# A change to a kernel

A Trainium2 kernel in raw Bass. Each change is traced through the code before it is run; then its result is given, and at the end why.

## The inputs

From the reference program:

~~~python
D_MODEL = 1024
BATCH = 1
SEQ = 512
DEPTH = 2
DEC_BATCH = 8
DEC_SEQ = 16
PAST_LEN = 1024
CHUNK = 64
Q_BLOCK = 128
N_A_LAYERS = max(1, DEPTH // 2)
N_B_LAYERS = DEPTH - N_A_LAYERS
DH_A = 64
H_A = D_MODEL // (2 * DH_A)
DV_A = 2 * DH_A
H_B = 16
DH_B = D_MODEL // H_B
D_FF = ((8 * D_MODEL + 3 * 256 - 1) // (3 * 256)) * 256
ROPE_THETA = 10000.0
EPS = 1e-6
kernel_name = 'yoco_diffattn_stickbreaking_stream_step'
_drawn_inputs = setup_inputs
def setup_inputs(seed: int = 0) -> dict:
    key = jax.random.key(seed)
    ks = jax.random.split(key, 20)
    def nrm(k, shape, scale=1.0):
        return jax.random.normal(k, shape, jnp.float32) * scale
    qkv_cols = 2 * H_A * 2 * DH_A + H_A * DV_A
    return {
        'x_prompt': nrm(ks[0], (BATCH, SEQ, D_MODEL)),
        'x_sample': nrm(ks[1], (DEC_BATCH, DEC_SEQ, D_MODEL)),
        'cache_k_a': nrm(ks[2], (N_A_LAYERS, DEC_BATCH, PAST_LEN, H_A, 2, DH_A)),
        'cache_v_a': nrm(ks[3], (N_A_LAYERS, DEC_BATCH, PAST_LEN, H_A, DV_A)),
        'cache_k_s': nrm(ks[4], (DEC_BATCH, PAST_LEN, H_B, DH_B)),
        'cache_v_s': nrm(ks[5], (DEC_BATCH, PAST_LEN, H_B, DH_B)),
        'norm_mix_g': 1.0 + nrm(ks[6], (DEPTH, D_MODEL), 0.02),
        'norm_ffn_g': 1.0 + nrm(ks[7], (DEPTH, D_MODEL), 0.02),
        'w_qkv_a': nrm(ks[8], (N_A_LAYERS, D_MODEL, qkv_cols), D_MODEL ** -0.5),
        'q_norm_g_a': 1.0 + nrm(ks[9], (N_A_LAYERS, DH_A), 0.02),
        'k_norm_g_a': 1.0 + nrm(ks[10], (N_A_LAYERS, DH_A), 0.02),
        'lambda_a': nrm(ks[11], (N_A_LAYERS, 4, DH_A), 0.1),
        'subln_g_a': 1.0 + nrm(ks[12], (N_A_LAYERS, DV_A), 0.02),
        'w_o_a': nrm(ks[13], (N_A_LAYERS, H_A * DV_A, D_MODEL), (H_A * DV_A) ** -0.5),
        'kv_norm_g': 1.0 + nrm(ks[14], (D_MODEL,), 0.02),
        'w_kv_s': nrm(ks[15], (D_MODEL, 2 * H_B * DH_B), D_MODEL ** -0.5),
        'w_q_b': nrm(ks[16], (N_B_LAYERS, D_MODEL, H_B * DH_B), D_MODEL ** -0.5),
        'w_o_b': nrm(ks[17], (N_B_LAYERS, H_B * DH_B, D_MODEL), (H_B * DH_B) ** -0.5),
        'w_gate_up': nrm(ks[18], (DEPTH, D_MODEL, 2 * D_FF), D_MODEL ** -0.5),
        'w_down': nrm(ks[19], (DEPTH, D_FF, D_MODEL), D_FF ** -0.5),
    }
def setup_inputs(seed=0):
    import zlib
    import numpy as np
    out = dict(_drawn_inputs(seed))
    spreads = {}
    factors = {'norm_ffn_g': 3.348,
     'q_norm_g_a': 3.154,
     'subln_g_a': 4.008,
     'kv_norm_g': 8.28,
     'cache_k_s': 4.686}
    for name, (base, spread) in spreads.items():
        noise = np.random.default_rng([zlib.crc32(name.encode()), seed]).standard_normal(out[name].shape)
        drawn = base * np.exp(spread * noise) if base else spread * noise
        out[name] = __import__('jax').numpy.asarray(drawn.astype(out[name].dtype))
    for name, factor in factors.items():
        out[name] = (out[name] * factor).astype(out[name].dtype)
    return out
~~~

## The kernel

This version passes the check below. Parts that the changes do not touch are left out, as marked.

~~~python
from contextlib import ExitStack
import numpy as np
import concourse.bass as bass
from concourse import mybir
F32 = mybir.dt.float32
F32R = mybir.dt.float32r
BF16 = mybir.dt.bfloat16
ALU = mybir.AluOpType
ACT = mybir.ActivationFunctionType
AX = mybir.AxisListType
P = 128
D = 1024
KT = D // P
SEQ, DEC_B, DEC_T, PAST = 512, 8, 16, 1024
# ... lines 15 to 21 left out
G = 2
KEYS = PAST + DEC_T
N_PAIRS = DEC_B * G
# ... lines 25 to 33 left out
S_G, S_SUB, S_QK, S_LAM, S_N = np.cumsum([0, 5 * KT, 1, 2 * DH, 4 * DH]).tolist()
# ... lines 35 to 42 left out
def program(nc, a_x, a_w, a_ka, a_va, a_ks, a_vs, a_masks, a_const, a_small, o_y, o_ka, o_va, o_ks, o_vs):
    with ExitStack() as ctx:
        def sem(name):
            return ctx.enter_context(nc.semaphore(name))
        def sb(stack, name, shape, dt=F32):
            return stack.enter_context(nc.sbuf_tensor(name, shape, dt))
        xT = sb(ctx, "xT", [P, KT, TOK])
        w_raw = sb(ctx, "w_raw", [P, 2, KT, UC])
        const = sb(ctx, "const", [P, C_N])
# ... lines 52 to 54 left out
        small = sb(ctx, "small", [P, S_N])
        ones = sb(ctx, "ones", [P, P])
        st = sb(ctx, "st", [P, 96 + 2 * DH])
        rows = sb(ctx, "rows", [P, 2, TOK])
        ident = const[:, C_ID:C_ID + P]
        lam = st[:, 0:1]
# ... lines 61 to 70 left out
            h_hi = sb(s, "h_hi", [P, KT, TOK], F32R)
# ... lines 72 to 96 left out
            sb(s, "pad_qkv", [P, 2 * KT * SEQ + TT * D])
            swn = sb(s, "swn", [P, G, P])
            swt0 = sb(s, "swt0", [P, KT * P])
            osb = sb(s, "osb", [P, G, P])
        with ExitStack() as s:
            sb(s, "pad_wa", [P, 4096 + KT * TOK + 4 * KT * UC + 2052])
            sub_lo = sb(s, "sub_lo", [P, SEQ], F32R)
            sb(s, "pad_sub", [P, 68])
            pp1_a = sb(s, "pp1_a", [P, 2, SEQ])
            sb(s, "pad_p", [P, 128])
            pw1_a = sb(s, "pw1_a", [P, 2, SEQ + 4])
            sb(s, "pad_sp", [P, 304])
            sp_a = sb(s, "sp_a", [P, PAST + P])
            sub_hi = sb(s, "sub_hi", [P, SEQ], F32R)
        with ExitStack() as s:
            up = sb(s, "up", [P, 2, TOK])
            p5 = sb(s, "p5", [P, 2, HALF])
            sb(s, "pad_up", [P, 128])
            sg = sb(s, "sg", [P, 2, TOK])
# ... lines 116 to 144 left out
        ps = ctx.enter_context(nc.psum_tensor("ps", [P, 8, 512], F32))
        def sems(prefix, names):
            return {n: sem(f"{prefix}_{n}") for n in names.split()}
        loaded = sems("in", "const masks small w0 w1 w2 tile0 tile2 x0 x1 x2 x3 raw0 raw1")
        piece = sems("first", "hi lo")
# ... lines 150 to 156 stand in the diff
        def layer(f):
            for c, n in enumerate(CHUNKS):
                yield from ((f"g{f}{c}", n, 0, 7), (f"d{f}{c}", 4, 2, 1))
# ... lines 160 to 175 left out
        def split_hi(act, ph, j, s, free=None):
            u = j + units[ph][0]
            if isinstance(u, int) and u >= UNITS:
                return
            raw_ready(act, ph, j, s)
            if free is not None:
                act.wait_ge(*free)
            elif not (isinstance(u, int) and u < 2):
                act.wait_ge(mm, tiles_before(ph, j - 1))
            nc.scalar.activation(w_hi[s][:, :, :], w_raw[:, s, :, :], ACT.Copy).then_inc(hi_done, 1)
        def split_hi_half(act, ph, h):
            raw_ready(act, ph, 0, 0)
            k = slice(h * KT // 2, (h + 1) * KT // 2)
            ins = nc.scalar.activation(w_hi[0][:, k, :], w_raw[:, 0, k, :], ACT.Copy)
            if h == 1:
                ins.then_inc(hi_done, 1)
# ... lines 192 to 210 left out
        def mm3(out, s_hi, s_lo, m_hi, m_lo, first, last):
            nc.tensor.matmul(out, s_hi, m_hi, start=first, stop=False, skip_group_check=True)
            nc.tensor.matmul(out, s_hi, m_lo, start=False, stop=False, skip_group_check=True)
            return nc.tensor.matmul(out, s_lo, m_hi, start=False, stop=last, skip_group_check=True)
        norm = sems("norm", "sq sum hi lo ms ln rstd cms cols")
        total, rstd_row, rstd_col = rows[:, 0, :], rows[:, 1, :], st[:, 64:64 + TT]
        class Norm:
# ... lines 218 to 223 left out
            def g(self, t, gain=None):
                c = S_G + (self.gain if gain is None else gain) * KT + t
                return small[:, c:c + 1]
# ... lines 227 to 246 left out
            def pe(self, pe, bank):
                pe.wait_ge(*self.summed)
                if self.cols:
                    for t in range(TT):
                        last = nc.tensor.matmul(ps[:, bank + 2, t:t + 1], total[:, t * P:(t + 1) * P], ones[:, 0:1],
                                                start=True, stop=True, skip_group_check=True)
                    last.then_inc(norm["cms"], 1)
                if self.rows:
                    for h in range(2):
                        last = nc.tensor.matmul(ps[:, bank + h, 0:HALF], ones[:, :],
# ... lines 257 to 271 left out
        mix = sems("mix", "f d s hi lo sq sum")
# ... lines 273 to 373 left out
        def token_evac(act, ph, m, dst, ev, before=None):
# ... lines 375 to 493 left out
        def residual_act(act, ph, after, hook, free=None):
# ... lines 495 to 502 left out
        def residual_dve(dve, ph, after, hook, ch=None, last_halves=False, x_back=None):
# ... lines 504 to 549 left out
        ff = sems("ff", "t p1 p5 u2 u3 g0 c12 c21 c22 g1 silu gu hi lo")
# ... lines 551 to 615 left out
        def gu_unit(pe, g, j, v, nm=None):
# ... lines 617 to 625 left out
            def product(i, pairs):
                (w1, w0), (m1, m0) = (s_hi[i], s_lo[i]), combos(i)
                for p in pairs:
                    if nm is not None:
                        pe.wait_ge(*nm.split(i, p))
                    for a, (w, m) in enumerate(((w1, m1), (w1, m0), (w0, m1))):
                        last = nc.tensor.matmul(ps[:, bank[i], 0:HALF], w[:, p, :], m[:, p, :],
                                                start=(i < 3 and p == 0 and a == 0), stop=(p == 3 and a == 2),
                                                skip_group_check=True)
# ... lines 635 to 889 left out
        landing = sems("ring", "r0 r1 r2 r3 r4 r5 r6 r7 r8 r9 nz")
        class Attention:
            def __init__(self, layer, ka, va):
# ... lines 893 to 896 left out
                self.s = sems("t" + layer, "kused vused "
# ... lines 898 to 931 left out
            def last_used(self, name):
                kind, n, h = [x for x in cache_order if self.place[x] == name][-1]
                return self.s[kind + "used"], 2 * n + h + 1
# ... lines 935 to 974 left out
            def pe_ps(self, k):
# ... lines 976 to 984 left out
                for c in range(2):
                    d = slice(c * DH, (c + 1) * DH)
                    nc.tensor.matmul(ps[:, B_PS + c, 0:n], qkp[d, t, i * P:(i + 1) * P], qkp[d, KT + t, 0:n],
                                     start=True, stop=False, skip_group_check=True)
                for h, q, m in ((0, M_Q0, M_KB), (1, M_Q1, M_KB)) if self.b else ((1, M_QA, M_KA),):
                    keys = slice(n - P + h * H, n - P + (h + 1) * H)
                    for c in range(2):
                        d = slice(c * DH, (c + 1) * DH)
                        last = nc.tensor.matmul(ps[:, B_PS + c, keys], steps[d, q:q + P], steps[d, m:m + H],
                                                start=False, stop=h == 1, skip_group_check=True)
                last.then_inc(s["ps"], 1)
            def pe_pt(self, k, r):
                pe, s = nc.tensor, self.s
                if r == 0:
                    pe.wait_ge(s["pw"], k + 1)
                if k == 0 and not self.b:
                    pe.wait_ge(qk["ev"], 6 * TT)
                self.copied(pe, self.rounds(k) + r + 1 - self.pt_banks)
                if self.pt_bank(k, r) == B_O:
                    self.wait(pe, s["oev"], (k + 1) // 2)
                for e, (c, j) in enumerate(self.blocks(k, r)):
                    src = self.odds(k, (k % QB + 1) * P)[:, c, j * P:(j + 1) * P] if self.b else \
                        self.pw[k % 2][:, c, j * P:(j + 1) * P]
                    last = nc.tensor.transpose(ps[:, self.pt_bank(k, r), e * P:(e + 1) * P], src, ident)
                last.then_inc(s["pt"], 1)
            def pe_pv(self, k):
# ... lines 1011 to 1021 left out
                for j in range(i + 1):
                    for c in range(self.maps):
                        last = nc.tensor.matmul(ps[c * m:(c + 1) * m, B_PV, q],
                                                v5[:, j, t * P + c * m:t * P + (c + 1) * m],
                                                wt[:, k % 2, c * (i + 1) + j, :], start=j == 0, stop=j == i,
                                                skip_group_check=True)
                last.then_inc(s["pv"], 1)
            def pe_s(self, n, part=range(2)):
# ... lines 1030 to 1039 left out
                for h in part:
# ... lines 1041 to 1044 left out
                    for t in range(4):
                        last = nc.tensor.matmul(ps[self.rows(t), self.bank(n) + h, :], q[:, 4 * g + t, :], kh[:, t, :],
                                                start=True, stop=True, skip_group_check=True)
# ... lines 1048 to 1052 left out
                for t in range(4):
                    out = ps[self.rows(t), self.bank(n) + 2, 0:DEC_T]
                    last = nc.tensor.matmul(out, q[:, 4 * g + t, :],
                                            qks[:, KT + 4 * g + t, b * DEC_T:(b + 1) * DEC_T], start=True,
                                            stop=not self.b, skip_group_check=True)
                    if self.b:
                        last = nc.tensor.matmul(out, ident[:, 0:32], new_mask[:, :],
                                                start=False, stop=True, skip_group_check=True)
                last.then_inc(s["s"], 1)
            def pe_w1(self, n):
                pe, s, p, bank = nc.tensor, self.s, self.weights(n), B_PS if self.early(n) else 0
                pe.wait_ge(self.p, n + 1)
                if n == 0 and self.b:
                    pe.wait_ge(kq["qev"], KT - 1)
                for k in range(4):
                    last = nc.tensor.transpose(ps[:, bank, k * P:(k + 1) * P], p[:, k * P:(k + 1) * P], ident)
                last.then_inc(s["w1"], 1)
            def pe_wn(self, n):
                s, p = self.s, self.weights(n)
                nc.tensor.wait_ge(self.p, n + 1)
                if n == 0 and self.b:
                    nc.tensor.wait_ge(kq["qev"], KT)
                if n <= G and not self.early(n):
                    nc.tensor.wait_ge(s["nz"], self.cleared + min(n + 1, G))
                first = PAST - n // G * DEC_T
                nc.tensor.transpose(self.turned_new(n), p[:, first:first + P], ident).then_inc(s["w0"], 1)
            def pe_w2(self, n):
                pe, s, p, bank = nc.tensor, self.s, self.weights(n), B_PS + 1 if self.early(n) else 1
                pe.wait_ge(self.p, n + 1)
                for k in range(4):
                    last = nc.tensor.transpose(ps[:, bank, k * P:(k + 1) * P], p[:, (4 + k) * P:(5 + k) * P], ident)
                last.then_inc(s["w2"], 1)
            def pe_early(self, unit, t):
                step = (unit, t)
                if step == (10, 0):
                    self.pe_s(0)
                elif step == (10, 3):
                    self.pe_w1(0)
                    self.pe_w2(0)
                    self.pe_wn(0)
                elif step == (11, 0):
# ... lines 1094 to 1099 stand in the diff
                if self.b:
                    for k, r in self.slot_rounds(n):
                        if self.pt_bank(k, r) == B_O:
                            self.copied(pe, self.rounds(k) + r + 1)
                elif n % 2 == 1 and n > 1:
# ... lines 1105 to 1108 left out
                for h in part:
# ... lines 1110 to 1113 left out
                    for k in range(4):
                        for t in range(4):
                            last = nc.tensor.matmul(out[self.rows(t), :], swt[g][:, 4 * h + k, self.rows(t)],
                                                    vh[:, k, t * P:(t + 1) * P], start=h == 0 and k == 0, stop=False,
                                                    skip_group_check=True)
# ... lines 1119 to 1122 left out
                for t in range(4):
                    last = nc.tensor.matmul(out[self.rows(t), :], swn[:, g, self.rows(t)],
                                            v5[:, QB, g * 512 + t * P:g * 512 + (t + 1) * P], start=False, stop=True,
                                            skip_group_check=True)
                last.then_inc(s["pvs"], 1)
            def pe_o(self, n):
                s, g = self.s, n % G
                nc.tensor.wait_ge(s["oev"], n + 1)
                if n + 1 == N_PAIRS:
                    nc.tensor.wait_ge(s["wn"], N_PAIRS)
                    nc.tensor.wait_ge(s["o"], n)
                if self.b:
                    last = nc.tensor.transpose(ps[:, B_N, OT_C:OT_C + P], osb[:, g, :], ident)
                else:
                    last = nc.tensor.matmul(ps[:, B_N, OT_C:OT_C + 64], osb[:, g, :], sel[:, :], start=True, stop=True,
# ... lines 1138 to 1171 stand in the diff
                self.pe_pv(STEPS - 1)
            def pe_b(self, pe):
                for n in range(N_PAIRS):
                    k = 2 * n
                    rounds = self.slot_rounds(n)
                    self.pe_ps(k + 1)
                    if n % 2 == 1:
                        self.pe_pv(k - 2)
                    for j, r in rounds[:2]:
                        self.pe_pt(j, r)
                    self.pe_w1(n)
                    self.pe_w2(n)
                    self.pe_wn(n)
                    if n > 0:
                        self.pe_o(n - 1)
                    for j, r in rounds[2:]:
                        self.pe_pt(j, r)
                    if n + 1 < N_PAIRS:
                        self.pe_ps(k + 2)
                        self.pe_s(n + 1)
                        self.pe_v(n)
                    if n > 0:
                        self.pe_pv(k - 1)
                    if n % 2 == 1:
                        self.pe_pv(k)
                self.pe_v(N_PAIRS - 1)
                for r in range(2):
                    self.pe_pt(STEPS - 1, r)
                self.pe_o(N_PAIRS - 1)
                self.pe_pv(STEPS - 1)
# ... lines 1202 to 1208 left out
            def act_px(self, k):
                act, s, p, n = nc.scalar, self.s, k % 2, (k % QB + 1) * P
                act.wait_ge(s["pm"], k + 1)
                self.wait(act, s["pw"], k - 1)
                for c in range(2):
                    last = nc.scalar.activation(self.pp[p][:, c, 0:n], ps[:, B_PS + c, 0:n], ACT.Exp,
                                                bias=st[:, 8 + 2 * p + c:9 + 2 * p + c], scale=-1.0,
                                                accum_out=st[:, 12 + 2 * p + c:13 + 2 * p + c])
                last.then_inc(s["px"], 1)
            def odds(self, k, n):
                return self.left[k % 4][:, :, SEQ - n:SEQ]
            def act_pt(self, k, r):
                act, s = nc.scalar, self.s
                act.wait_ge(s["pt"], self.rounds(k) + r + 1)
                if r == 0:
                    self.wait(act, s["pv"], k - 1)
                n = len(self.blocks(k, r))
                nc.scalar.activation(wt[:, k % 2, 4 * r:4 * r + n, :].rearrange("p b q -> p (b q)"),
                                     ps[:, self.pt_bank(k, r), 0:n * P], ACT.Copy, bias=1.0 if self.b else 0.0,
                                     scale=-1.0 if self.b else 1.0).then_inc(s["pe"], 1)
# ... lines 1229 to 1240 left out
            def act_sx(self, n):
                act, s, g = nc.scalar, self.s, n % G
                if self.b:
                    act.wait_ge(s["s"], n + 1)
                    self.wait(act, s["p"], n)
                    nc.scalar.activation(sw[:, 0:KEYS], self.z(n), ACT.Sigmoid, scale=-1.0).then_inc(s["u"], 1)
                    self.wait(act, s["w2"], n - 1)
                    nc.scalar.activation(self.sp[g][:, 0:KEYS], self.z(n), ACT.Sigmoid).then_inc(s["x"], 1)
                else:
                    act.wait_ge(s["nm"], n + 1)
                    nc.scalar.activation(self.weights(n)[:, 0:KEYS], self.z(n), ACT.Exp, bias=st[:, 16 + g:17 + g], scale=-1.0,
                                         accum_out=st[:, 18 + g:19 + g]).then_inc(s["x"], 1)
            def act_w1(self, n):
                s = self.s
                nc.scalar.wait_ge(s["w1"], n + 1)
                nc.scalar.activation(swt[n % G][:, 0:4, :].rearrange("p k c -> p (k c)"),
                                     ps[:, B_PS if self.early(n) else 0, :], ACT.Copy)\
                    .then_inc(s["wev"], 1)
# ... lines 1259 to 1263 left out
            def act_osb(self, n):
                act, s, g = nc.scalar, self.s, n % G
                act.wait_ge(s["pvs"], n + 1)
                if self.b:
                    last = nc.scalar.activation(osb[:, g, :], ps[:, B_O, 0:P], ACT.Copy)
                else:
                    act.wait_ge(s["rl"], n + 1)
                    last = nc.scalar.activation(osb[:, g, :], self.out(n), ACT.Copy, scale=st[:, 20 + g:21 + g])
                last.then_inc(s["oev"], 1)
# ... lines 1273 to 1276 left out
            def act_his(self, g):
                t = slice(4 * g, 4 * g + 4)
                nc.scalar.activation(o_hi[:, t, SEQ:TOK], qks[:, t, :], ACT.Copy).then_inc(self.s["his"], 1)
# ... lines 1280 to 1311 stand in the diff
                act.wait_ge(self.s["pw"], STEPS - 1)
                self.sub_sq(7)
                for w in stored:
                    act.wait_ge(*w)
                self.act_hi(5)
                self.act_osb(N_PAIRS - 1)
                self.act_pt(STEPS - 1, 0)
# ... lines 1319 to 1331 left out
            def act_b(self, act, first, stored):
                self.act_pu(0)
                self.act_sx(0)
                for n in range(N_PAIRS):
                    k = 2 * n
                    rounds = self.slot_rounds(n)
                    if n == N_PAIRS - 5:
# ... lines 1339 to 1341 left out
                    if n % 2 == 0:
                        self.act_pt(*rounds[0])
                    self.act_w1(n)
                    self.act_w2(n)
                    for j, r in rounds[1:2]:
                        self.act_pt(j, r)
                    for j, r in rounds[2:]:
                        self.act_pt(j, r)
                    if k + 2 < STEPS:
                        self.act_pu(k + 2)
                    if n >= N_PAIRS - 5:
                        self.act_hi(n - (N_PAIRS - 5))
                    if n + 1 < N_PAIRS:
                        self.act_sx(n + 1)
                    else:
                        act.wait_ge(*self.last_used("w_hi0"))
                        split_hi(act, first, 0, 0)
                    if n + 1 < N_PAIRS:
                        self.act_osb(n)
                    if n % 2 == 0 and n > 0:
                        self.act_po(n // 2 - 1)
                self.act_osb(N_PAIRS - 1)
                for r in range(2):
                    self.act_pt(STEPS - 1, r)
                self.act_po(KT - 1)
                self.act_hi(5)
                act.wait_ge(self.s["o"], N_PAIRS)
# ... lines 1369 to 1372 left out
            def dve_pm(self, ch, k):
                s, p, n = self.s, k % 2, (k % QB + 1) * P
                nc.vector.wait_ge(s["ps"], k + 1)
                self.wait(nc.vector, s["px"], k - 1)
                nc.vector.tensor_reduce(st[:, 8 + 2 * p:10 + 2 * p], ps[:, B_PS:B_PS + 2, 0:n], AX.X, ALU.min)\
                    .then_inc(s["pm"], 1)
            def dve_comb(self, ch, k):
                s, p, n = self.s, k % 2, (k % QB + 1) * P
                nc.vector.wait_ge(s["px"], k + 1)
                self.wait(nc.vector, s["pt"], k - 1)
                l, r = st[:, 12 + 2 * p:14 + 2 * p], st[:, 56 + 2 * p:58 + 2 * p]
                w = self.pw[p][:, 0, 0:n]
                ch.link(nc.vector.reciprocal(r, l))
                ch.link(nc.vector.tensor_scalar(w, self.pp[p][:, 1, 0:n], r[:, 1:2], neg_lam, ALU.mult, ALU.mult))
                nc.vector.scalar_tensor_tensor(w, self.pp[p][:, 0, 0:n], r[:, 0:1], w, ALU.mult, ALU.add)\
                    .then_inc(s["pw"], 1)
# ... lines 1389 to 1399 left out
            def dve_q(self, b, tiles=slice(0, KT)):
                s = self.s
                self.wait(nc.vector, s["s"], 2 * b - 2)
                new = slice(b * DEC_T, (b + 1) * DEC_T)
                for c in range(2):
                    rows_ = slice(c * DH, (c + 1) * DH)
                    last = nc.vector.tensor_scalar(self.qs[rows_, b % 2, tiles, c * DEC_T:(c + 1) * DEC_T],
                                                   qks[rows_, tiles, new], 1.0, None, ALU.mult)
                last.then_inc(s["q"], 1)
            def dve_sm(self, n):
                s, g = self.s, n % G
                nc.vector.wait_ge(s["s"], n + 1)
                nc.vector.tensor_reduce(st[:, 16 + g:17 + g], self.z(n), AX.X, ALU.min).then_inc(s["nm"], 1)
            def dve_rl(self, n):
                s, g = self.s, n % G
                nc.vector.wait_ge(s["x"], n + 1)
                self.wait(nc.vector, s["oev"], n - 1)
                nc.vector.reciprocal(st[:, 20 + g:21 + g], st[:, 18 + g:19 + g]).then_inc(s["rl"], 1)
# ... lines 1418 to 1424 left out
            def dve_wn(self, n):
                s, g = self.s, n % G
                nc.vector.wait_ge(s["w0"], n + 1)
                self.wait(nc.vector, s["otr"], n)
                own = const[:, C_B0 + n // G:C_B0 + n // G + 1]
                nc.vector.tensor_scalar(swn[:, g, :], self.turned_new(n), own, None, ALU.mult).then_inc(s["wn"], 1)
            def dve_w2(self, n):
                s = self.s
                nc.vector.wait_ge(s["w2"], n + 1)
                nc.vector.tensor_copy(swt[n % G][:, 4:8, :].rearrange("p k c -> p (k c)"),
                                      ps[:, B_PS + 1 if self.early(n) else 1, :])\
                    .then_inc(s["wne"], 1)
            def dve_o(self, n):
                b, g = divmod(n, G)
                nc.vector.wait_ge(self.s["otr"], n + 1)
                dst = qks[:, 4 * g:4 * g + 4, b * DEC_T:(b + 1) * DEC_T]
                if self.b:
                    o = ps[:, B_N, OT_C:OT_C + P].rearrange("p (t c q) -> p t c q", t=4, c=2)
                    nc.vector.tensor_scalar(dst[0:DH], o[0:DH, :, 0, :], 1.0, None, ALU.mult)
                    last = nc.vector.tensor_scalar(dst[DH:P], o[DH:P, :, 1, :], 1.0, None, ALU.mult)
                else:
                    o = ps[:, B_N, OT_C:OT_C + 64].rearrange("p (t q) -> p t q", t=4)
                    last = nc.vector.tensor_scalar(dst, o, 1.0, None, ALU.mult)
                last.then_inc(self.s["o"], 1)
# ... lines 1449 to 1463 left out
            def dve_a_begin(self, dve, ch):
# ... lines 1465 to 1467 left out
                self.dve_q(0)
            def dve_a(self, dve, ch, begin, ended, first, stored):
                s = self.s
                self.dve_sm(0)
                self.dve_w2(0)
                self.dve_wn(0)
                self.dve_rl(0)
                self.dve_pm(ch, 0)
# ... lines 1476 to 1491 stand in the diff
                    if n % 2 == 0 and n + 2 < N_PAIRS:
                        self.dve_q(n // 2 + 1)
                    if n + 1 < N_PAIRS:
                        if n % 2 == 0:
                            self.dve_sm(n + 1)
# ... lines 1497 to 1505 stand in the diff
                dve.wait_ge(s["pvs"], N_PAIRS)
                self.dve_lo(0)
                self.dve_lo(1)
                self.dve_o(N_PAIRS - 1)
# ... lines 1510 to 1522 left out
            def dve_b_begin(self, dve, ch):
# ... lines 1524 to 1526 left out
                self.dve_q(0, slice(0, KT // 2))
                self.dve_prod(ch, 0)
            def dve_new(self, n):
                self.dve_wn(n)
                if n > 0:
                    self.dve_o(n - 1)
            def dve_b(self, dve, ch, first, stored):
                dve.wait_ge(kq["qev"], KT)
                self.dve_q(0, slice(KT // 2, KT))
                for n in range(N_PAIRS):
# ... lines 1537 to 1540 left out
                    if n % 2 == 0 and n + 2 < N_PAIRS:
                        self.dve_q(n // 2 + 1)
                    if k + 2 < STEPS:
                        self.dve_prod(ch, k + 2)
                    if n + 1 < N_PAIRS:
                        self.dve_sprod(ch, n + 1)
                dve.wait_ge(*self.last_used("w_lo0"))
                split_lo(dve, first, 0, 0)
                dve.wait_ge(self.s["pvs"], N_PAIRS)
# ... lines 1550 to 1555 left out
                self.dve_o(N_PAIRS - 1)
# ... lines 1557 to 1571 left out
            def sub_sq(self, r):
                act, s = nc.scalar, self.s
                if r in (7, 9):
                    act.wait_ge(s["o"], 15 if r == 7 else N_PAIRS)
# ... lines 1576 to 1589 left out
            def sub_pe(self, r):
                pe, s = nc.tensor, self.s
                if r < 7:
                    pe.wait_ge(s["sl"], r + 1)
                    self.wait(pe, s["ln"], r)
                    nc.tensor.matmul(self.sub_ps(r), ones_r[:, :], sub_hi[:, :], start=True, stop=False)
                    nc.tensor.matmul(self.sub_ps(r), ones_r[:, :], sub_lo[:, :], start=False, stop=True)\
                        .then_inc(s["ms"], 1)
                    return
                pe.wait_ge(s["sq"], r + 1)
                pe.wait_ge(*((s["oev"], N_PAIRS) if r == 9 else (s[("wev", "wne")[r - 7]], N_PAIRS)))
                nc.tensor.matmul(self.sub_ps(r), ones[:, :], self.sub_buf(r)[:, 0, :], start=True, stop=True)\
                    .then_inc(s["ms"], 1)
# ... lines 1603 to 1616 left out
        kq = sems("b", "kev vev qev stored shifted diff")
        mix1 = sems("mix1", "hi lo free")
        def kq_pe(pe, ph, ev, m_hi, m_lo, h_ready, ready=(), mid=None, ahead=None, frees0=((), ()),
                  between=None):
            for j in range(4):
                first = j == 0
                if j == 3 and ahead is not None:
                    ahead()
                frees = frees0 if first else [[(ev, j * 2 - 1)], [(ev, j * 2)]]
# ... lines 1626 to 1667 left out
        ta, tb = Attention("A", a_ka, a_va), Attention("B", a_ks, a_vs)
# ... lines 1669 to 1671 left out
        def _(sp_):
# ... lines 1673 to 1686 left out
            for i in range(4):
# ... lines 1688 to 1691 left out
                if i == 0:
                    sp_.dma_start(small[:, :], a_small).then_inc(loaded["small"], 16)
# ... lines 1694 to 1696 left out
            sp_.dma_start(const[:, :], a_const).then_inc(loaded["const"], 16)
# ... lines 1698 to 1701 left out
            ta.loads(sp_, slice(0, 5), {"x0": x_free, "x1": x_free, "work0": [(norm["sum"], KT - 1)]})
            load_units(4, u_a)
            load(u_a, 0)
            ta.loads(sp_, slice(5, None), {"raw1": [(lo_done, splits[u_a - 1])],
                                           "w_hi0": [(mm, tiles_before("qkv", 11))],
                                           "w_hi1": [(mm, tiles_before("oa", 0))]})
            sp_.wait_ge(*ta.last_used("raw1"))
            load(u_a + 1, 1)
            sp_.wait_ge(*ta.last_used("x0"))
            sp_.wait_ge(*ta.last_used("x1"))
            sp_.wait_ge(ta.s["s"], N_PAIRS)
# ... lines 1713 to 1721 left out
            tb.loads(sp_, slice(0, None), {"x0": [(kept, 16), (mix1["lo"], KT)], "raw1": [(lo_done, splits[u_b - 1])],
                                           "w_hi0": [(mm, tiles_before("qb", 3))],
                                           "work0": [(mm, tiles_before("ob", 0))]})
            sp_.wait_ge(*tb.last_used("raw1"))
            load(u_b + 1, 1)
            sp_.wait_ge(*tb.last_used("x1"))
# ... lines 1728 to 1742 left out
        def _(pool):
# ... lines 1744 to 1748 left out
            for j in range(4):
                if j == 2:
                    ta.pad(pool, 0, (mm, tiles_before("qkv", 11)))
# ... lines 1752 to 1755 left out
            ta.pad(pool, 1, (mm, tiles_before("oa", 0)))
# ... lines 1757 to 1771 left out
        def _(act):
            first = norms["mix0"]
            nc.scalar.preload_act_table_set("natural_log_exp_and_others")
            first_hi(act, 0)
            act.wait_ge(setup["small"], 1)
            x_tile = [(loaded[n], 16) for n in ("tile0", "x0", "tile2", "x1", "x2", "x2", "x3", "x3")]
            for i in range(4):
                if i > 0:
                    first_hi(act, i)
                first.hi(act, i, x_tile[i])
            for t in range(4, KT):
                first.hi(act, t, x_tile[t])
            split_hi(act, "qkv", 1, 1)
            for t in range(KT):
                first.square(act, t, x_tile[t])
            act.wait_ge(loaded["masks"], 16)
            nc.scalar.activation(steps[:, :], v5[:, 0, 0:M_S], ACT.Copy)
            nc.scalar.activation(ones_r[:, :], ones[:, :], ACT.Copy)
            nc.scalar.activation(new_mask[:, :], v5[:, 0, M_S:M_N], ACT.Copy).then_inc(setup["const"], 1)
            split_hi(act, "qkv", 2, 0)
            first.root(act, 5)
            act.wait_ge(setup["lam"], 1)
            nc.scalar.activation(st[:, 4:6], st[:, 4:6], ACT.Exp).then_inc(setup["lam"], 1)
            act.wait_ge(norm["cols"], 2)
            act.wait_ge(setup["const"], 1)
            token_evac(act, "qkv", 0, lambda t: stage[:, t, :], qk["ev"])
            for m in range(1, 5):
# ... lines 1799 to 1801 left out
                split_hi(act, "qkv", 2 * m + 1, 1)
                qk_square(act, b)
                qk_root(act, b)
                split_hi(act, "qkv", 2 * m + 2, 0)
# ... lines 1806 to 1813 left out
                    token_evac(act, "qkv", m, lambda t: v5[:, t, 0:2 * UC], qk["ev"])
            split_hi(act, "qkv", 11, 1)
            ta.act_sx(0)
# ... lines 1817 to 1823 stand in the diff
            for j in range(4):
                split_hi(act, "ks", j + 1, 1 - j % 2)
                if j == 0:
# ... lines 1827 to 1832 left out
            for m in range(2):
                split_hi(act, "vs", 2 * m + 1, 1)
                split_hi(act, "vs", 2 * m + 2, 0)
                token_evac(act, "vs", m, lambda t: v5[:, t, m * 2 * UC:(m + 1) * 2 * UC], kq["vev"])
            for j in range(3):
                split_hi(act, "qb", j + 1, 1 - j % 2)
            nc.scalar.preload_act_table_set("sigmoid_and_others")
            tb.act_b(act, "ob", [(kq["stored"], 64)])
            nc.scalar.preload_act_table_set("natural_log_exp_and_others")
            residual_act(act, "ob", lambda a: first_his(a, "g10", range(4)), pair_act(1))
            ffn_act(act, 1, norms["ffn1"], nothing)
# ... lines 1844 to 1850 stand in the diff
            nc.vector.tensor_scalar(q_gain, q_gain, -SCALE, None, ALU.mult)
            nc.vector.tensor_scalar(gsub, small[:, S_SUB:S_SUB + 1], 1.0 - LAM_INIT, None, ALU.mult)\
                .then_inc(setup["small"], 1)
# ... lines 1854 to 1861 left out
            l4 = small[:, S_LAM:S_N].rearrange("p (a b d) -> p a b d", a=2, b=2)
            tmp = st[:, 96:96 + 2 * DH].rearrange("p (a d) -> p a d", a=2)
            ch.link(nc.vector.tensor_tensor(tmp, l4[:, :, 0, :], l4[:, :, 1, :], ALU.mult))
            nc.vector.tensor_reduce(st[:, 4:6], tmp, AX.X, ALU.add).then_inc(setup["lam"], 1)
            dve.wait_ge(loaded["const"], 16)
            dve.wait_ge(setup["small"], 1)
            cos = const[:, C_COS:C_SIN].rearrange("p (t d) -> p t d", t=TT)
            sin = const[:, C_SIN:C_N].rearrange("p (t d) -> p t d", t=TT)
            for w in range(2):
                g = [small[:, S_QK + w * DH + 32 * h:S_QK + w * DH + 32 * h + 32].unsqueeze(1)
# ... lines 1872 to 1876 left out
            last.then_inc(setup["done"], 1)
            dve.wait_ge(setup["lam"], 2)
            ch.link(nc.vector.scalar_tensor_tensor(lam, st[:, 4:5], LAM_INIT, st[:, 5:6], ALU.add, ALU.subtract))
            nc.vector.tensor_scalar(neg_lam, lam, -1.0, None, ALU.mult)
            nc.vector.scalar_tensor_tensor(coef, const[:, C_B:C_B + 1], lam, const[:, C_A:C_A + 1],
                                           ALU.mult, ALU.add)
            dve.wait_ge(setup["done"], 1)
# ... lines 1884 to 1889 left out
            ta.dve_a_begin(dve, ch)
            split_lo(dve, "qkv", 11, 1)
            ta.dve_a(dve, ch, [(mm, tiles_before("qkv", 11))], (mm, tiles_before("oa", 0)), "oa", [(qk["vstored"], 64)])
# ... lines 1893 to 1912 left out
                   between=lambda: tb.dve_sprod(ch, 0))
            tb.dve_b(dve, ch, "ob", [(kq["stored"], 64)])
            residual_dve(dve, "ob", lambda e: first_los(e, "g10", range(4)), pair_dve(norms["ffn1"]), x_back=48)
# ... lines 1916 to 1921 stand in the diff
            for j in range(2, 9):
                token_unit(pe, "qkv", j, qk["ev"])
                qk_transposes(pe, j - 2)
            token_unit(pe, "qkv", 9, qk["ev"], between=lambda t: qk_transposes(pe, 7) if t == 2 else None)
            pe.wait_ge(qk["tev"], 8)
            pe.wait_ge(setup["const"], 1)
            for j in (10, 11):
                token_unit(pe, "qkv", j, qk["ev"], between=lambda t: ta.pe_early(j, t))
            ta.pe_a(pe)
            output_pe(pe, "oa", 0, ta.prompt_ready, ta.sample_ready, lambda k: ta.sub_pe(8) if k == 1 else ta.sub_pe(9) if k == 3 else None)
# ... lines 1932 to 1936 left out
            kq_pe(pe, "qb", kq["qev"], h2_hi, h_lo, (mix1["lo"], 0),
                  frees0=[[(kq["vev"], TT + 2)], [(kq["vev"], TT + 4)]],
                  ahead=lambda: tb.pe_ps(0), between=lambda: tb.pe_s(0))
# ... lines 1940 to 1976 left out
def kernel(x_prompt, x_sample, cache_k_a, cache_v_a, cache_k_s, cache_v_s, norm_mix_g, norm_ffn_g, w_qkv_a,
# ... lines 1978 to 1997 left out
    small = np.concatenate([
# ... lines 1999 to 2005 left out
    ins = {
        "x": feature_major(x), "w": weights, "k_a": keys_of(np.asarray(cache_k_a)),
        "v_a": values_of(np.asarray(cache_v_a)), "k_s": keys_of(np.asarray(cache_k_s)),
        "v_s": values_of(np.asarray(cache_v_s)), "masks": masks, "consts": consts, "small": small}
# ... lines 2010 to 2025 left out
~~~

## The check

Each version is built for the chip and then run in the instruction-level simulator with its race detector on. The run must end, and the outputs must be finite and agree with the reference within bounds. A version can fail by a data race, a semaphore race, a deadlock, NaN or inf, wrong values, a read of memory that it has not written, or a refusal by the build. The simulator fills memory that was never written with NaN and refuses most reads of bytes that still belong to an earlier tile.

## Change 1, to the kernel above

~~~diff
--- before.py
+++ after.py
@@ -150,7 +150,7 @@
         hi_done, lo_done = sem("w_hi_done"), sem("w_lo_done")
         mm = sem("mm")
         dve_steps = sem("dve_steps")
-        setup = sems("setup", "small const lam done")
+        setup = sems("setup", "ones small const lam done")
         qk = sems("qk", "ev sq ms ln rstd rot tr tev stored vstored")
         stored = sem("stored")
         settled = sem("settled")
@@ -1094,6 +1094,9 @@
                     self.pe_v(0)
                 elif step == (11, 1):
                     self.pe_ps(0)
+                elif step == (11, 3):
+                    self.pe_ps(1)
+                    self.pe_s(1)
             def pe_v(self, n, part=range(2)):
                 pe, s = nc.tensor, self.s
                 b, g = divmod(n, G)
@@ -1138,34 +1141,44 @@
                                             skip_group_check=True)
                 last.then_inc(s["otr"], 1)
             def pe_a(self, pe):
-                for n in range(N_PAIRS):
+                self.pe_ps(2)
+                self.pe_pt(0, 0)
+                self.pe_w1(1)
+                self.pe_pt(1, 0)
+                self.pe_w2(1)
+                self.pe_pv(0)
+                self.pe_ps(3)
+                self.pe_pt(2, 0)
+                self.pe_wn(1)
+                self.pe_o(0)
+                self.pe_pv(1)
+                self.pe_pv(2)
+                self.pe_ps(4)
+                self.pe_s(2)
+                self.pe_v(1)
+                for n in range(2, N_PAIRS):
                     k = 2 * n
                     self.pe_ps(k + 1)
                     if n % 2 == 1:
                         self.pe_pv(k - 2)
-                    if n > 0:
-                        self.pe_pt(k - 1, 0)
-                    if n > 0:
-                        self.pe_w1(n)
+                    self.pe_pt(k - 1, 0)
+                    self.pe_w1(n)
                     if n % 2 == 1:
                         self.pe_pt(k, 0)
-                    if n > 0:
-                        self.pe_w2(n)
+                    self.pe_w2(n)
                     if n % 2 == 0:
                         self.pe_pt(k, 0)
-                    if n > 0:
-                        self.pe_wn(n)
-                        self.pe_o(n - 1)
-                        if n % 2 == 1 and n > 1:
-                            self.sub_pe((n - 3) // 2)
-                        self.pe_pv(k - 1)
+                    self.pe_wn(n)
+                    self.pe_o(n - 1)
+                    if n % 2 == 1:
+                        self.sub_pe((n - 3) // 2)
+                    self.pe_pv(k - 1)
                     if n % 2 == 1:
                         self.pe_pv(k)
                     if n + 1 < N_PAIRS:
                         self.pe_ps(k + 2)
                         self.pe_s(n + 1)
-                    if n > 0:
-                        self.pe_v(n)
+                    self.pe_v(n)
                 self.pe_pt(STEPS - 1, 0)
                 self.sub_pe(7)
                 self.pe_o(N_PAIRS - 1)
@@ -1280,32 +1293,38 @@
             def act_a(self, act, begin, first, stored):
                 for w in begin:
                     act.wait_ge(*w)
-                for n in range(N_PAIRS):
+                self.act_sx(1)
+                self.act_pt(0, 0)
+                self.act_px(2)
+                self.act_w1(1)
+                self.act_pt(1, 0)
+                self.act_px(3)
+                self.act_pt(2, 0)
+                self.act_px(4)
+                self.act_sx(2)
+                for n in range(2, N_PAIRS):
                     k = 2 * n
-                    if n > 0:
-                        if n > 1:
-                            self.act_osb(n - 1)
-                        if n + 1 == N_PAIRS:
-                            act.wait_ge(*self.last_used("w_hi0"))
-                            split_hi(act, first, 0, 0)
-                        self.act_pt(k - 1, 0)
+                    self.act_osb(n - 1)
+                    if n + 1 == N_PAIRS:
+                        act.wait_ge(*self.last_used("w_hi0"))
+                        split_hi(act, first, 0, 0)
+                    self.act_pt(k - 1, 0)
                     if n % 2 == 1:
                         self.act_pt(k, 0)
                     self.act_px(k + 1)
                     if n % 2 == 0:
                         self.act_pt(k, 0)
-                    if n > 0:
-                        self.act_w1(n)
-                    if n % 2 == 0 and n > 0:
+                    self.act_w1(n)
+                    if n % 2 == 0:
                         self.act_po(n // 2 - 1)
                         self.sub_sq(n // 2 - 1)
-                    if n % 2 == 1 and n > 1:
+                    if n % 2 == 1:
                         self.sub_ln((n - 3) // 2)
                     if n >= N_PAIRS - 5:
                         self.act_hi(n - (N_PAIRS - 5))
                     if k + 2 < STEPS:
                         self.act_px(k + 2)
-                    if n % 2 == 0 and n > 0:
+                    if n % 2 == 0:
                         self.sub_high(n // 2 - 1)
                     if n + 1 < N_PAIRS:
                         self.act_sx(n + 1)
@@ -1476,16 +1495,30 @@
                 for w in begin:
                     dve.wait_ge(*w)
                 self.dve_comb(ch, 0)
+                self.dve_pm(ch, 1)
+                self.dve_sm(1)
                 dve.wait_ge(*ended)
+                self.dve_comb(ch, 1)
                 nc.vector.tensor_scalar(sel[:, :], const[:, C_SEL:C_SEL + 64], coef, None, ALU.mult)
-                for n in range(N_PAIRS):
+                self.dve_pm(ch, 2)
+                self.dve_q(1)
+                self.dve_comb(ch, 2)
+                self.dve_w2(1)
+                self.dve_pm(ch, 3)
+                self.dve_wn(1)
+                self.dve_o(0)
+                self.dve_rl(1)
+                self.dve_comb(ch, 3)
+                self.dve_pm(ch, 4)
+                self.dve_comb(ch, 4)
+                self.dve_sm(2)
+                for n in range(2, N_PAIRS):
                     k = 2 * n
                     self.dve_pm(ch, k + 1)
-                    if n > 0:
-                        self.dve_w2(n)
-                        self.dve_wn(n)
-                        self.dve_o(n - 1)
-                        self.dve_rl(n)
+                    self.dve_w2(n)
+                    self.dve_wn(n)
+                    self.dve_o(n - 1)
+                    self.dve_rl(n)
                     self.dve_comb(ch, k + 1)
                     if k + 2 < STEPS:
                         self.dve_pm(ch, k + 2)
@@ -1497,9 +1530,9 @@
                         self.dve_comb(ch, k + 2)
                         if n % 2 == 1:
                             self.dve_sm(n + 1)
-                    if n % 2 == 0 and n > 0:
+                    if n % 2 == 0:
                         self.sub_low(n // 2 - 1)
-                    if n % 2 == 1 and n > 1:
+                    if n % 2 == 1:
                         self.sub_y((n - 3) // 2)
                 dve.wait_ge(*self.last_used("w_lo0"))
                 split_lo(dve, first, 0, 0)
@@ -1817,7 +1850,7 @@
             ta.act_w1(0)
             act.wait_ge(mm, tiles_before("qkv", 11))
             token_evac(act, "qkv", 5, lambda t: v5[:, t, 2 * UC:4 * UC], qk["ev"],
-                       lambda t: ta.act_osb(0) if t == 2 else ta.act_px(0) if t == 3 else None)
+                       lambda t: ta.act_osb(0) if t == 2 else ta.act_px(0) if t == 3 else ta.act_px(1) if t == 4 else None)
             ta.act_a(act, [(mm, tiles_before("oa", 0)), (qk["stored"], 64)], "oa", [(qk["vstored"], 64)])
             residual_act(act, "oa", lambda a: first_his(a, "g00", range(4)), pair_act(0))
             ffn_act(act, 0, norms["ffn0"], whole_act(norms["kv"], X_F0 - KT))
@@ -1844,7 +1877,7 @@
         @block.vector
         def _(dve):
             ch = Chain(dve, dve_steps)
-            nc.vector.memset(ones[:, :], 1.0)
+            nc.vector.memset(ones[:, :], 1.0).then_inc(setup["ones"], 1)
             nc.vector.memset(eps, EPS)
             dve.wait_ge(loaded["small"], 16)
             q_gain = small[:, S_QK:S_QK + DH]
@@ -1916,6 +1949,9 @@
             ffn_dve(dve, ch, 1, norms["ffn1"], nothing)
         @block.tensor
         def _(pe):
+            pe.wait_ge(setup["ones"], 1)
+            for i in range(20):
+                nc.tensor.matmul(ps[:, 7, 0:P], ones[:, :], ones[:, :], start=True, stop=True, skip_group_check=True)
             first_unit(pe, norms["mix0"].ready)
             token_unit(pe, "qkv", 1, qk["ev"], between=lambda t: norms["mix0"].pe(pe, 5) if t == 1 else None)
             pe.wait_ge(loaded["const"], 16)
~~~

### Trace

1. The hunks, in order.
- `setup` gains a semaphore `ones`.
- `pe_early` gains step (11, 3): `pe_ps(1)`, then `pe_s(1)`. They write banks `B_PS` to `B_PS+1` and the score banks of pair 1.
- `pe_a`: trips 0 and 1 are unrolled and reordered; the loop starts at 2.
- `act_a`: the same unrolling; `act_px(1)` is gone from it.
- `dve_a`: the same; `dve_pm(ch, 1)` and `dve_sm(1)` now stand before `dve.wait_ge(*ended)`.
- The `token_evac` hook of unit pair 5 runs `ta.act_px(1)` at t == 4, so `pp[1]` is written there.
- The `memset` of `ones` increments `setup["ones"]`. PE waits on it and runs 20 matmuls into `ps[:, 7, 0:P]`.

2. Warm-up. Are the operands written? `nc.vector.memset(ones[:, :], 1.0).then_inc(setup["ones"], 1)` fills all 128 by 128 fp32 values, and PE waits for 1. The Trainium skill (PSUM page) asks for a semaphore on the producing engine instruction, and this one is. The output is 128 fp32 columns of one bank, with `start=True`. Nobody reads it. Later TensorE writes to bank 7 follow in program order, and matmuls start and complete in order. A later group opening with `start=True` clears the bits. `memset` is the only incrementer and 1 the only wait value. This closes.

3. Range of the hook. TOK is 512 + 128 = 640, so TT = 5 and t runs 0 to 4. Step t == 4 exists, so `act_px(1)` runs once, and `px` still counts px(0), px(1), px(2).

4. Can the new early steps deadlock? PE issues `pe_ps(0)` at (11, 1) and `pe_ps(1)` at (11, 3). ACT `act_px(0)` at t == 3 needs `pm` 1, which needs `ps` 1: available. DVE waits for `mm` up to unit 11, then runs `dve_comb(0)` (px 1) and `dve_pm(1)` (ps 2, px 1). `act_px(1)` at t == 4 needs `pm` 2. PE can issue `pe_ps(1)` after tile (11, 3) and a px(0) that depends only on earlier tiles. No cycle appears in the printed lines; the waits at the head of `pe_ps` and `pe_s` are left out.

5. Could `pe_s(1)` overwrite token tiles that have not been evacuated? Before, it followed `pe_pt(0, 0)`, whose `pe.wait_ge(qk["ev"], 6 * TT)` waits for 30 evacuations. Now it comes earlier. The body of `bank(n)` and the opening waits of `pe_s` are left out. If `pe_ps(1)` waits for px 1, as reuse of `B_PS` requires, then px(0) sits on ACT behind the evacuations of tiles 0 to 2, and ACT is strict FIFO. Banks 0 to 2 would then be free. This stays unproved but is coherent with the choice of t == 3.

6. The unrolled heads against each other.
- PE: ps2, pt0, w1(1), pt1, w2(1), pv0, ps3, pt2, wn(1), o(0), pv1, pv2, ps4, s2, v1.
- ACT: sx1, pt0, px2, w1(1), pt1, px3, pt2, px4, sx2.
- DVE: comb0, pm1, sm1, `ended`, comb1, sel, pm2, q1, comb2, w2(1), pm3, wn1, o0, rl1, comb3, pm4, comb4, sm2.

px2 needs pm 3, after ps2. PE pt1 needs pw 2 from comb1, which needs px 2. PE pv0 needs the copy of pt0. ps3 needs px2. pt2 needs pw 3 from comb2, which needs px 3 and pt 1. `dve_wn(1)` needs w0 2 and otr 1; PE supplies both after pt2. px3 needs pm3, which follows w2(1). PE pv2 needs ACT's pt2, behind px3: available. ps4, pm4, px4, comb4 (pt 3) and sm2 (s 3) follow in order. No cycle.

7. Slots in the head. Slot 1 of `pw` is written by comb1, then by comb3 after pt 2. Columns 8 to 11 of `st`: pm2 waits px 1, pm3 waits px 2. `dve_q(1)` waits on nothing for b = 1 (2*1-2 = 0) and uses the other half of `qs`. `sel` is written before `dve_wn(1)`, `dve_o(0)` and the `w0` and `o` exchanges; pe_o(0) reads it, and PE has met pw 3 from comb2, after `sel` on the FIFO of DVE. This closes.

8. Middle and last trips. For n = 2, 3, ..., 15 only guards that were always true were dropped. `n % 2 == 1` for n ≥ 2 equals the old `n % 2 == 1 and n > 1`. The last trip n = 15 keeps its tail.

9. The memory that `act_px(1)` writes. Which waits stood in front of it before? `act_a` begins with `for w in begin: act.wait_ge(*w)`, where `begin` is `[(mm, tiles_before("oa", 0)), (qk["stored"], 64)]`: every qkv matmul finished and four stores landed. The first ACT operation after them was `act_px(1)`. Now it runs in the hook at t == 4, before both.

10. Is `pp[1]` in reused memory? `pp1_a` lies in an overlay: `pad_wa` is 4096 + 5120 + 8192 + 2052 = 19460 floats, `sub_lo` ends at 19972, `pad_sub` at 20040, so `pp1_a` is [20040, 21064). `pw1_a`, `pad_sp` end at 22528. Without the 2052 the pad is 17408, and 22528 - 17408 = 5120 = KT*TOK. The overlay therefore lines up with a token-sized qkv buffer or a group of buffers of that size. The names of the tenants are left out (lines 72 to 96).

11. What would collide? px(1) has n = 256 and writes [20040, 20296) and [20552, 20808). If a [KT, TOK] operand starts at 17408, the second range begins at offset 3144, that is k = 4, column 584, inside tile 4 (512 to 640). Unit 11's tile 4 reads this column while ACT is still ahead of its evacuation. If the tenant is the staging buffer instead, only `qk["stored"]` orders the DMA reads.

12. Does another edge order them? px(1) waits `pm` 2, from `dve_pm(1)`, which stands before `dve.wait_ge(*ended)`; DVE has only met `mm` of `tiles_before("qkv", 11)`. `pe_ps(1)` is issued around (11, 3), so it does not cover the reads of tile 4. None of these waits on `stored`. By contrast `dve_comb(1)`, writing neighbour `pw1_a`, stays behind `ended`. No printed edge replaces the lost `mm` wait.

13. Weighing. Warm-up, counts and the unrolled order close. The lost guard on `pp1_a` is the strongest fault: an overlaid buffer written ahead of the waits that preceded its first use. Its tenant is not printed, so the finding is probable rather than certain. The forecast is an unordered write over bytes that TensorE or a store DMA still reads, reported as a data race; failing that, the version passes.

Verdict before the run: it fails with a data race (chance of passing: 40 in 100).

### Result

The version failed with a data race.

~~~text
RaceCondition: Single-core race (core 0)
WRITE(pp1_a) without proper synchronization with prior op READ(h_hi) which is PE instruction #891, but this WRITE is only synchronized with PE instructions through #878.
Prior Instruction I-8260 :  PE Matmult out=[dt.float32@ps_set+2048:[[4096, 128], [1, 512]]] in=[dt.float32r@w_hi1_set:[[2048, 128], [1, 512]], dt.float32r@h_hi_set+3072:[[5120, 128], [1, 128]]] start_tensor_calc=False stop_tensor_calc=False tile_size=(128, 128) tile_position=(0, 0) 
Current Instruction I-1135 : ACT Activation out=[dt.float32@pp1_a_set+512:[[1024, 128], [1, 256]], dt.float32@st_set+15:[[224, 128], [1, 1]]] in=[dt.float32@ps_set+3072:[[4096, 128], [1, 256]], dt.float32@st_set+11:[[224, 128], [1, 1]], -1, 0] func=ActivationFunctionType.Exp  update:S[tA_px]++1
  Fi
~~~

## Trying a fix

Step 11 found this: PE #891 reads h_hi from 3072 (k = 4, columns 512 to 639), under `act_px(1)`'s write at `pp1_a` + 512, synchronized only through #878. The write must follow the last qkv tile, so it moves behind `token_evac` and an explicit `mm` wait.

~~~diff
--- before.py
+++ after.py
@@ -1851,5 +1851,7 @@
             act.wait_ge(mm, tiles_before("qkv", 11))
             token_evac(act, "qkv", 5, lambda t: v5[:, t, 2 * UC:4 * UC], qk["ev"],
-                       lambda t: ta.act_osb(0) if t == 2 else ta.act_px(0) if t == 3 else ta.act_px(1) if t == 4 else None)
+                       lambda t: ta.act_osb(0) if t == 2 else ta.act_px(0) if t == 3 else None)
+            act.wait_ge(mm, tiles_before("oa", 0))
+            ta.act_px(1)
             ta.act_a(act, [(mm, tiles_before("oa", 0)), (qk["stored"], 64)], "oa", [(qk["vstored"], 64)])
             residual_act(act, "oa", lambda a: first_his(a, "g00", range(4)), pair_act(0))
~~~

The wait covers every qkv matmul, so all reads of `h_hi` precede the write. The store wait stays behind: staging likely coexists with `h_hi` and so lies elsewhere. `px` keeps its order and count, and `dve_comb(1)` already follows the same `mm` count. PE reaches that tile unless the left-out head of `pe_s(1)` waits for `px` 2, which is unlikely. A second fault around the early scores could still be hidden, but passing is more likely. Chance of passing: 80 in 100.

The patched version passed the check.

The run confirms that ordering `act_px(1)` behind the last qkv tile removes the race; the patched version was not run on a chip. It cures the fault. It gives up the hook's t == 4 place and the chance to run `act_px(1)` before the last tile is finished. The evacuation of that tile is ACT's own work, so `act_px(1)` could only stand before or after it. The `mm` wait inside the hook, before `act_px(1)`, is another place. The staging layout and the head of `pe_s(1)` were guessed from left-out lines.

## Why change 1 failed

The deciding rule comes from the message and the code: an overlaid write needs an edge behind the old tenant's last read of the bytes it overwrites. Before the change `act_px(1)` had that edge from `act_a`'s wait for `tiles_before("oa", 0)`. On a chip (not run) the engines are ordered only by semaphores, as the Trainium skill's architecture page states, so tile 4 could take exponentials as inputs.

The trace in hindsight. The forecast was right. Steps 9, 11 and 12 decided it.

Step 10 says "The names of the tenants are left out"; the line `h_hi = sb(s, "h_hi", [P, KT, TOK], F32R)` is printed, 5120 floats per partition, and only its placement is not. Step 13's "Its tenant is not printed" is false for the same reason. Step 4 gives `dve_pm(1)` a wait for px 1, but `self.wait(nc.vector, s["px"], k - 1)` asks for 0 at k = 1; px 1 is met already because `dve_comb(ch, 0)` stands before it on DVE, so the conclusion is unchanged.

The base 17408 in steps 10 and 11 rested on the pad arithmetic; the message agrees with it but does not print it. Steps 4 and 5 rested on the unseen waits of `pe_ps` and `pe_s`; the patched version keeps those calls, so the simulator found no fault there. The staging doubt of steps 11 and 12 also stays unreported.

To carry over. When a write into an overlaid buffer moves ahead of a wait on the old tenant's readers, compute its exact range in the tenant's layout and check that the last reads its remaining semaphore chain does not cover lie outside that range; where they do not, put a wait for those reads in front of the write.
